# A change to a kernel

A Trainium2 kernel in Tile. Each change is traced through the code before it is run; then its result is given, and at the end why.

## The inputs

From the reference program:

~~~python
D_MODEL = 1024
BATCH = 1
SEQ = 256
DEPTH = 2
HEAD_DIM = 64
N_HEADS = D_MODEL // HEAD_DIM
N_MIXERS = 4
GROUP_HEADS = N_HEADS // N_MIXERS
GROUP_WIDTH = GROUP_HEADS * HEAD_DIM
D_FF = 4 * D_MODEL
NORM_EPS = 1e-6
Q_BLOCK = 128
NEG_INF = -1e30
FORCE = 1e30
TINY = 1e-30
N_BUCKETS = 32
MAX_DISTANCE = 128
N_BIAS_HEADS = 3 * GROUP_HEADS
MOBA_BLOCK = 256
MOBA_TOPK = 3
MOBA_Q_CHUNK = 64
NSA_KV_DIM = HEAD_DIM
CMP_LEN = 32
CMP_STRIDE = 16
CMP_HIDDEN = 256
SLC_LEN = 64
SLC_TOPN = 4
WINDOW = 512
DIFF_HALF = HEAD_DIM // 2
SPLIT_SIZES = ((GROUP_WIDTH,) * 3
               + (GROUP_WIDTH,) * 3
               + (GROUP_WIDTH,)
               + (NSA_KV_DIM,) * 6
               + (3 * GROUP_HEADS,)
               + (GROUP_WIDTH,) * 3)
D_IN = sum(SPLIT_SIZES)
kernel_name = "hybrid_sb_moba_nsa_diff_block"
_drawn_inputs = setup_inputs
def setup_inputs(seed: int = 0) -> dict:
    key = jax.random.key(seed)
    ks = jax.random.split(key, 17)
    f32 = jnp.float32
    def nrm(k, shape, scale):
        return jax.random.normal(k, shape, f32) * scale
    return {
        "x": nrm(ks[0], (BATCH, SEQ, D_MODEL), 1.0),
        "w_in": nrm(ks[1], (DEPTH, D_MODEL, D_IN), D_MODEL ** -0.5),
        "w_out": nrm(ks[2], (DEPTH, D_MODEL, D_MODEL), D_MODEL ** -0.5),
        "w_up": nrm(ks[3], (DEPTH, D_MODEL, D_FF), D_MODEL ** -0.5),
        "w_down": nrm(ks[4], (DEPTH, D_FF, D_MODEL), D_FF ** -0.5),
        "norm_attn": 1.0 + nrm(ks[5], (DEPTH, D_MODEL), 0.05),
        "norm_mlp": 1.0 + nrm(ks[6], (DEPTH, D_MODEL), 0.05),
        "cmp_pos_k": nrm(ks[7], (DEPTH, CMP_LEN, HEAD_DIM), 0.1),
        "cmp_pos_v": nrm(ks[8], (DEPTH, CMP_LEN, HEAD_DIM), 0.1),
        "cmp_k_w1": nrm(ks[9], (DEPTH, CMP_LEN * HEAD_DIM, CMP_HIDDEN), (CMP_LEN * HEAD_DIM) ** -0.5),
        "cmp_k_w2": nrm(ks[10], (DEPTH, CMP_HIDDEN, HEAD_DIM), CMP_HIDDEN ** -0.5),
        "cmp_v_w1": nrm(ks[11], (DEPTH, CMP_LEN * HEAD_DIM, CMP_HIDDEN), (CMP_LEN * HEAD_DIM) ** -0.5),
        "cmp_v_w2": nrm(ks[12], (DEPTH, CMP_HIDDEN, HEAD_DIM), CMP_HIDDEN ** -0.5),
        "diff_lambda": nrm(ks[13], (DEPTH, 4, DIFF_HALF), 0.1),
        "diff_subln": 1.0 + nrm(ks[14], (DEPTH, HEAD_DIM), 0.05),
        "rel_bias": nrm(ks[15], (N_BUCKETS, N_BIAS_HEADS), 0.2),
        "final_norm": 1.0 + nrm(ks[16], (D_MODEL,), 0.05),
    }
def setup_inputs(seed=0):
    import zlib
    import numpy as np
    out = dict(_drawn_inputs(seed))
    spreads = {}
    factors = {'cmp_pos_k': 27.529, 'cmp_pos_v': 3.232, 'diff_lambda': 11.904}
    for name, (base, spread) in spreads.items():
        noise = np.random.default_rng([zlib.crc32(name.encode()), seed]).standard_normal(out[name].shape)
        drawn = base * np.exp(spread * noise) if base else spread * noise
        out[name] = jnp.asarray(drawn.astype(out[name].dtype))
    for name, factor in factors.items():
        out[name] = (out[name] * factor).astype(out[name].dtype)
    return out
~~~

## The kernel

This version passes the check below. Parts that the changes do not touch are left out, as marked.

~~~python
# ... lines 1 to 4 stand in the diff
import concourse.tile as tile
from concourse import mybir
from concourse._compat import with_exitstack
F32 = mybir.dt.float32
F32R = mybir.dt.float32r
AF = mybir.ActivationFunctionType
ALU = mybir.AluOpType
PSUM = bass.MemoryType.PSUM
DEPTH = 2
D = 1024
# ... lines 15 to 24 stand in the diff
    GOFF[_n] = _o
    _o += 8 * _w
def _columns():
    start = np.cumsum([0] + [256] * 7 + [64] * 6 + [12] + [256] * 3)
    names = ("sbq sbk sbv mbq mbk mbv nsq kc vc ks vs kw vw g dfq dfk dfv").split()
    col = {n: np.arange(start[i], start[i + 1]) for i, n in enumerate(names)}
    cat = lambda *a: np.concatenate([col[n] for n in a])
    return {"nqk": cat("nsq", "ks", "kw", "kc", "vc"), "vg": cat("sbv", "vs", "vw", "g"),
            "sqk": cat("sbq", "sbk"), "dqk": cat("dfq", "dfk"), "v2": cat("dfv", "mbv"),
            "mqk": cat("mbq", "mbk")}
C_ID, C_TRI, C_BD, C_MSB, C_S, C_VAL, C_ONE = 0, 128, 256, 384, 640, 656, 658
C_N = 659
def _constants():
# ... lines 38 to 52 left out
    large = 16 + (np.log(nf / np.float32(16)) / np.float32(math.log(8.0)) * np.float32(16)).astype(np.int32)
    bucket = np.where(n < 16, n, np.minimum(large, 31))
    hot = np.zeros((32, 512), np.float32)
    hot[bucket, np.arange(512)] = 1.0
    rows = np.zeros((12, 513), np.float32)
    rows[:, :512] = np.where(dist < 0, NEG, 0.0)[None, :]
    rows[:8, 512] = 8.0
    rows[8:, 512] = math.sqrt(32.0)
# ... lines 61 to 67 stand in the diff
    cp = ctx.enter_context(tc.tile_pool(name="consts", bufs=1))
    wp = ctx.enter_context(tc.tile_pool(name="weights", bufs=1))
    ap = ctx.enter_context(tc.tile_pool(name="acts", bufs=1))
    pp = ctx.enter_context(tc.tile_pool(name="psum", bufs=1, space=PSUM))
    def ps_acc():
        return pp.tile([128, 512], F32, name="acc", tag="acc", bufs=4)
    def ps_att():
        return pp.tile([128, 512], F32, name="att", tag="att", bufs=3)
    def ps_av():
        return pp.tile([128, 512], F32, name="av", tag="av", bufs=1)
    def t2(dt=F32):
        return ap.tile([128, 512], dt, name="t2", tag="t2", bufs=10)
    def small(n, dt=F32):
        return ap.tile([128, n], dt, name=f"sm{n}", tag=f"sm{n}", bufs=8)
    def mm(o, a, b, start, stop):
        nc.tensor.matmul(o, a, b, start=start, stop=stop, skip_group_check=True)
    cnt = [0]
    def evac(o, i):
        cnt[0] += 1
        if cnt[0] % 2:
            nc.scalar.activation(o, i, AF.Copy)
        else:
            nc.vector.tensor_copy(o, i)
    def split(hi, lo, src):
        nc.scalar.activation(hi, src, AF.Copy)
        nc.vector.tensor_sub(lo, src, F(hi))
# ... lines 94 to 98 left out
    c = cp.tile([128, C_N], F32, name="cst")
# ... lines 100 to 102 left out
    ident = c[:, C_ID:C_ID + 128]
    idr = cp.tile([128, 128], F32R, name="idr")
    nc.vector.tensor_copy(idr, ident)
    msb = cp.tile([128, 256], F32R, name="msb")
    nc.vector.tensor_copy(msb, c[:, C_MSB:C_MSB + 256])
    negone = cp.tile([128, 128], F32, name="negone")
# ... lines 109 to 111 left out
    onecol = c[:, C_ONE:C_ONE + 1]
    Bt = cp.tile([128, 12, 256], F32, name="Bt")
    Bc = cp.tile([128, 2, 4, 16], F32, name="Bc")
    lam = cp.tile([128, DEPTH], F32, name="lam")
    gsub = cp.tile([128, DEPTH], F32, name="gsub")
    def setup_bias():
        tb = ap.tile([32, 12], F32, name="tb")
        nc.scalar.dma_start(tb, table)
        ht = t2()
        nc.scalar.dma_start(ht[:32], hot)
        rt = ap.tile([12, 513], F32, name="rt", tag="rt")
        nc.scalar.dma_start(rt, rows)
        p = ps_att()
        mm(p[:12], tb, ht[:32], True, True)
        vb = t2()
        nc.vector.scalar_tensor_tensor(vb[:12], p[:12], rt[:, 512:513], rt[:, :512], op0=ALU.mult, op1=ALU.add)
        scr = nc.dram_tensor("bias_scratch", (12, 512), F32).ap()
        nc.scalar.dma_start(scr, vb[:12])
        for g in range(6):
            hk = t2()
            nc.scalar.dma_start(hk.rearrange("p (h j) -> p h j", h=2),
                                bass.AP(tensor=scr.tensor, offset=scr.offset + 2 * g * 512,
                                        ap=[[1, 128], [512, 2], [1, 256]]))
            hs = hk.rearrange("p (h j) -> p h j", h=2)
            rev = bass.AP(tensor=hs.tensor, offset=hs.offset + 255, ap=[hs.ap[0], hs.ap[1], [-1, 256]])
            nc.vector.tensor_copy(Bt[:, 2 * g:2 * g + 2, :], rev)
        nc.vector.memset(Bc, 8.0 * NEG)
        nc.vector.tensor_copy(Bc[:, 1, :, 0:15], Bt[:, 4:8, 31:256:16])
        nc.vector.tensor_copy(Bc[:, 0, :, 0:7], Bt[:, 4:8, 159:256:16])
    def setup_small():
# ... lines 142 to 145 left out
        for l in range(DEPTH):
            for i in range(2):
                b = l * 128 + i * 64
                nc.vector.scalar_tensor_tensor(scr[:, :32], lv[:, b:b + 32], 1.0, lv[:, b + 32:b + 64],
                                               op0=ALU.mult, op1=ALU.mult, accum_out=d[:, 2 * l + i:2 * l + i + 1])
        e = small(4)
        nc.scalar.activation(e, d, AF.Exp)
        for l in range(DEPTH):
            li = 0.8 - 0.6 * math.exp(-0.3 * l)
            nc.vector.scalar_tensor_tensor(lam[:, l:l + 1], e[:, 2 * l:2 * l + 1], li,
                                           e[:, 2 * l + 1:2 * l + 2], op0=ALU.add, op1=ALU.subtract)
        sl = small(2)
        nc.scalar.dma_start(sl, subln)
# ... lines 159 to 173 stand in the diff
        for t in range(2):
            for k4 in range(2):
                p = ps_att()
                for kk in range(4):
                    k = 4 * k4 + kk
                    nc.tensor.transpose(p[:, kk * 128:(kk + 1) * 128], src[t][:, k * 128:(k + 1) * 128], ident)
                for kk in range(4):
                    k = 4 * k4 + kk
                    g = gn[:, gi, k:k + 1]
                    pk = p[:, kk * 128:(kk + 1) * 128]
                    h, lo = xh[:, k, t * 128:(t + 1) * 128], xl[:, k, t * 128:(t + 1) * 128]
# ... lines 185 to 194 left out
    def make_rstd(t):
        ms = meansq(t)
        r = small(1)
        nc.gpsimd.tensor_tensor(r, ms, half, op=ALU.pow)
        return r
    def normed():
        res = []
        for t in range(2):
            r = make_rstd(t)
            xn = ap.tile([128, D], F32, name="xn", tag="xn", bufs=2)
# ... lines 205 to 241 stand in the diff
        lo = ap.tile([128, 2, 256], F32R, name="qtl", tag="qt", bufs=14)
        hf, lf = (a.rearrange("p a b -> p (a b)") for a in (h, lo))
        if scale is None:
            split(hf, lf, p)
        else:
            nc.scalar.activation(hf, p, AF.Copy, scale=scale)
            nc.vector.scalar_tensor_tensor(lf, p, scale, F(hf), op0=ALU.mult, op1=ALU.subtract)
        return h, lo
    def mm3(o, a, b, start=True, stop=True):
        mm(o, a[0], b[0], start, False)
        mm(o, a[0], b[1], False, False)
        mm(o, a[1], b[0], False, stop)
    def view(pr, f):
        return f(pr[0]), f(pr[1])
    def soft_scores(p, P, bias, scale, nm, sm):
        nc.vector.tensor_tensor_reduce(out=P, in0=p, in1=bias, scale=-scale, scalar=3e38,
                                       op0=ALU.add, op1=ALU.min, accum_out=nm)
        nc.scalar.activation(P, P, AF.Exp, bias=nm, scale=-1.0, accum_out=sm)
    def pt_blocks(P):
        p = ps_att()
        nc.tensor.transpose(p[:, 0:128], P[:, 256:384], ident)
        nc.tensor.transpose(p[:, 128:256], P[:, 0:128], ident)
        nc.tensor.transpose(p[:, 256:384], P[:, 128:256], ident)
        o = t2()
        evac(o[:, :384], p[:, :384])
        return o
    def av(oT, hh, PT, v0, v1, start, stop):
        o = oT[64 * hh:64 * hh + 64]
        mm(o[:, 0:256], v0, PT[:, 0:256], start, False)
        mm(o[:, 128:256], v1, PT[:, 256:384], False, stop)
    def to_mix(src):
        h = ap.tile([128, 256], F32R, name="mixh", tag="mix", bufs=16)
        lo = ap.tile([128, 256], F32R, name="mixl", tag="mix", bufs=16)
# ... lines 275 to 289 stand in the diff
        nc.vector.reciprocal(r, r)
        return r
    def head(pr, h, w=64):
# ... lines 293 to 341 stand in the diff
            nc.scalar.activation(y, v, AF.Ln)
            nc.scalar.activation(y, y, AF.Exp, scale=-0.5)
            w = t2()
            nc.vector.tensor_mul(w[:, :256], y, y)
            nc.vector.scalar_tensor_tensor(w[:, :256], w[:, :256], -0.5, v, op0=ALU.mult, op1=ALU.mult)
            nc.vector.scalar_tensor_tensor(y, w[:, :256], 1.5, y, op0=ALU.add, op1=ALU.mult)
# ... lines 348 to 386 stand in the diff
        nc.scalar.dma_start(pst, pos[l])
        for kv in range(2):
            xm = ap.tile([128, 16, 2, 16], F32R, name="xm", tag="xm", bufs=2)
            for b in range(2):
                ps = pc[64 * kv:64 * kv + 64, b:b + 1]
                src = bass.AP(tensor=ps.tensor, offset=ps.offset, ap=[ps.ap[0], [2, 16], [16, 15]])
                xf = XF[64 * b:64 * b + 64, kv, :, 0:15]
                evac(xf, src)
# ... lines 395 to 411 stand in the diff
            for hc in range(2):
                mm(p[:, hc * 16:hc * 16 + 16], o[:32, hc * 128:(hc + 1) * 128], c[:32, C_S:C_S + 16], True, True)
            evac(Hd[:, kv * 32:(kv + 1) * 32], p[:, :32])
        H = Hd[:, :64].rearrange("p (a b) -> p a b", b=16)
        G = ap.tile([128, 4, 4, 32], F32, name="G", tag="G", bufs=1)
        nc.vector.memset(G, 0.0)
        Xh, U = t2(), t2()
        v3 = lambda a: a[:, :60].rearrange("p (a b) -> p a b", b=15)
        nc.vector.tensor_add(v3(Xh), H[:, :, 0:15], H[:, :, 15:16].to_broadcast([128, 4, 15]))
# ... lines 421 to 431 left out
        w2 = ap.tile([128, 2, 2, 64], F32, name="w2", tag="w2", bufs=2)
# ... lines 433 to 439 left out
        for i in range(2):
            r = slice(64 * i, 64 * i + 64)
            split(KC[0][r, i], KC[1][r, i], p[r, 0:16])
        p = ps_att()
        for hc in range(2):
            mm(p[:, 0:64], G[:, 2 + hc].rearrange("p a b -> p (a b)"), w2[:, 1, hc], hc == 0, hc == 1)
        VC = ap.tile([128, 64], F32, name="VC", tag="VC", bufs=2)
        evac(VC, p[:, 0:64])
        return VC
    Pc = cp.tile([128, 2, 4, 32], F32, name="Pc")
    nc.vector.memset(Pc, 0.0)
# ... lines 451 to 457 stand in the diff
            r, o = slice(64 * b, 64 * b + 64), slice(64 - 64 * b, 128 - 64 * b)
# ... lines 459 to 523 stand in the diff
        for t in range(2):
            nc.scalar.activation(Vs[:, t], acc[t][:, 0:256], AF.Copy)
            nc.vector.tensor_copy(Vn[:, t], acc[t][:, 256:384])
# ... lines 527 to 563 stand in the diff
    def mlp(l):
        xh, xl = make_xT(2 * l + 1, [xs[:, t] for t in range(2)])
        r2 = [small(1), small(1)]
        for t in range(2):
            nc.vector.reciprocal(r2[t], meansq(t))
# ... lines 569 to 575 stand in the diff
                    mm(o, hi[:, ks], xh[:, k], c2 == 0 and k == 0, False)
                    mm(o, hi[:, ks], xl[:, k], False, False)
                    mm(o, lo[:, ks], xh[:, k], False, k == 7)
            r, s = t2(), t2()
# ... lines 580 to 599 stand in the diff
            down(j, h)
            h = nxt
        for t in range(2):
            for f in range(2):
                sl = xs[:, t, f * 512:(f + 1) * 512]
                nc.vector.scalar_tensor_tensor(sl, acc[t][f], r2[t], sl, op0=ALU.mult, op1=ALU.add)
    for l in range(DEPTH):
        mix = attention(l, make_xT(2 * l, normed()))
        out_proj(l, mix)
        mlp(l)
    fn = wp.tile([128, 2048], F32, name="wraw", tag="wraw", bufs=3)
    nc.sync.dma_start(fn[:, :D], fnorm.to_broadcast([128, D]))
    ov = out.rearrange("b (t p) d -> p (b t) d", p=128)
    for t in range(2):
# ... lines 614 to 619 stand in the diff
    w = a["w_in"].reshape(DEPTH, 8, 128, D_IN).transpose(0, 2, 1, 3)
    w_in = np.concatenate([w[..., col[n]].reshape(DEPTH, 128, -1) for n, _ in GROUPS], axis=2)
    w_up = a["w_up"].reshape(DEPTH, 8, 128, 16, 2, 128).transpose(0, 3, 2, 4, 1, 5).reshape(DEPTH, 16, 128, 2048)
    w_down = a["w_down"].reshape(DEPTH, 16, 2, 128, D).transpose(0, 1, 3, 2, 4).reshape(DEPTH, 16, 128, 2048)
    w_out = a["w_out"].reshape(DEPTH, 4, 2, 128, D).transpose(0, 1, 3, 2, 4).reshape(DEPTH, 4, 128, 2048)
    cols = lambda g: g.reshape(DEPTH, 8, 128).transpose(2, 0, 1)
    gains = np.stack([cols(a["norm_attn"]), cols(a["norm_mlp"])], axis=2).reshape(128, 2 * DEPTH, 8)
    pos = np.stack([a[f"cmp_pos_{n}"].reshape(DEPTH, 16, 128).transpose(0, 2, 1) for n in "kv"], axis=2)
    cw1 = np.stack([a[f"cmp_{n}_w1"].reshape(DEPTH, 16, 128, 256).transpose(0, 2, 1, 3).reshape(DEPTH, 128, 4096)
                    for n in "kv"], axis=1)
    cw2 = np.stack([a[f"cmp_{n}_w2"].reshape(DEPTH, 2, 128, 64).transpose(0, 2, 1, 3) for n in "kv"], axis=2)
    subln = np.concatenate([a["diff_subln"]] * 2, axis=1).T
    cst, hot, rows = _constants()
# ... lines 633 to 636 left out
def kernel(**inputs):
# ... lines 638 to 643 left out
    for name, v in layout(inputs):
        v = np.ascontiguousarray(v)
        arrays[f"in_{name}_dram"] = v
        args.append(nc.dram_tensor(f"in_{name}_dram", v.shape, _mybir.dt.from_np(v.dtype),
                                   kind="ExternalInput").ap())
    args.append(nc.dram_tensor("out_0_dram", (1, SEQ, D), _mybir.dt.float32, kind="ExternalOutput").ap())
# ... lines 650 to 653 left out
~~~

## The check

Each version is built for the chip and then run in the instruction-level simulator with its race detector on. The run must end, and the outputs must be finite and agree with the reference within bounds. A version can fail by a data race, a semaphore race, a deadlock, NaN or inf, wrong values, a read of memory that it has not written, or a refusal by the build. The simulator fills memory that was never written with NaN and refuses most reads of bytes that still belong to an earlier tile. Tile gives a tile its slot at its first write; tiles of one tag take their slots in the order in which the code first writes them, while other ready work may be reordered; a deadlock over slots is found when the kernel is built.

## Change 1, to the kernel above

~~~diff
--- before.py
+++ after.py
@@ -1,4 +1,5 @@
 import math
+from collections import deque
 from contextlib import ExitStack
 import numpy as np
 import concourse.bass as bass
@@ -15,10 +16,14 @@
 SEQ = 256
 D_IN = 2956
 EPS = 1e-6
+ACTIVE = 3
+AHEAD = 2
+SHARE = 1.3
+POOL_SHARE = 3
 TINY = 1e-30
 NEG = -1e30
 N_CMP = 15
-GROUPS = (("vg", 396), ("nqk", 512), ("sqk", 512), ("dqk", 512), ("v2", 512), ("mqk", 512))
+GROUPS = (("vg", 396), ("sqk", 512), ("nqk", 512), ("dqk", 512), ("v2", 512), ("mqk", 512))
 GOFF = {}
 _o = 0
 for _n, _w in GROUPS:
@@ -61,7 +66,7 @@
     return c, hot, rows
 @with_exitstack
 def trunk(ctx: ExitStack, tc: tile.TileContext, x, w_in, w_out, w_up, w_down, gains, pos, cw1, cw2,
-          lamv, subln, table, fnorm, cst, hot, rows, out, dbg=None):
+          lamv, subln, table, fnorm, cst, hot, rows, out, dbg=None, fin=None):
     nc = tc.nc
     R = lambda ap: ap.bitcast(F32R)
     F = lambda ap: ap.bitcast(F32)
@@ -159,15 +164,50 @@
         for l in range(DEPTH):
             li = 0.8 - 0.6 * math.exp(-0.3 * l)
             nc.vector.tensor_scalar_mul(gsub[:, l:l + 1], sl[:, l:l + 1], 1.0 - li)
-    def wstream(src, n, parts):
-        raw = wp.tile([128, 2048], F32, name="wraw", tag="wraw", bufs=3)
-        nc.sync.dma_start(raw[:, :n], src)
-        m = n // parts
-        for i in range(parts):
+    n_parts = [0]
+    class Weights:
+        def __init__(self, src, n, parts, share=POOL_SHARE):
+            self.src, self.n, self.m, self.raw, self.share = src, n, n // parts, None, share
+        def load(self):
+            if self.raw is None:
+                self.raw = wp.tile([128, 2048], F32, name="wraw", tag="wraw", bufs=3)
+                nc.sync.dma_start(self.raw[:, :self.n], self.src)
+            return self.raw
+        def part(self, i):
+            raw = self.load()
             hi = wp.tile([128, 1024], F32R, name="whi", tag="whi", bufs=4)
             lo = wp.tile([128, 1024], F32R, name="wlo", tag="wlo", bufs=4)
-            split(hi[:, :m], lo[:, :m], raw[:, i * m:(i + 1) * m])
-            yield hi, lo
+            src = raw[:, i * self.m:(i + 1) * self.m]
+            nc.scalar.activation(hi[:, :self.m], src, AF.Copy)
+            n_parts[0] += 1
+            eng = nc.gpsimd if self.share and n_parts[0] % self.share == 0 else nc.vector
+            eng.tensor_sub(lo[:, :self.m], src, F(hi[:, :self.m]))
+            return hi, lo
+    queue = deque()
+    credit = [0.0]
+    def advance(c):
+        credit[0] += c
+        while credit[0] > 0 and queue:
+            g = queue.popleft()
+            cost = next(g, None)
+            if cost is None:
+                continue
+            credit[0] -= cost
+            queue.insert(min(len(queue), ACTIVE - 1), g)
+        if not queue:
+            credit[0] = 0.0
+    def drain(done):
+        while queue and not done():
+            advance(0.5)
+    def run_steps(steps):
+        steps = list(steps)
+        ready = deque()
+        for i, (w, part, use, cost) in enumerate(steps):
+            while len(ready) < AHEAD and i + len(ready) < len(steps):
+                w2, p2 = steps[i + len(ready)][:2]
+                ready.append(w2.part(p2))
+            use(*ready.popleft())
+            advance(cost * SHARE)
     def make_xT(gi, src):
         xh = ap.tile([128, 8, 256], F32R, name="xh", tag="xh", bufs=1)
         xl = ap.tile([128, 8, 256], F32R, name="xl", tag="xl", bufs=1)
@@ -205,37 +245,32 @@
             nc.vector.tensor_scalar_mul(xn, xs[:, t], r)
             res.append(xn)
         return res
-    def wgroup(l, name):
-        n = dict(GROUPS)[name]
-        o = GOFF[name]
-        k = 0
-        for piece in range(2):
-            for hi, lo in wstream(w_in[l, :, o + piece * 4 * n:o + (piece + 1) * 4 * n], 4 * n, 2):
-                for kk in range(2):
-                    yield k, hi[:, kk * n:(kk + 1) * n], lo[:, kk * n:(kk + 1) * n]
-                    k += 1
-    def proj_tok(l, name, xT):
+    def proj(l, name, xT, tok):
         n = dict(GROUPS)[name]
         xh, xl = xT
         acc = [ps_acc(), ps_acc()]
-        ws = list(wgroup(l, name))
-        for k, wh, wl in ws:
-            for t in range(2):
-                sl = slice(t * 128, (t + 1) * 128)
-                mm(acc[t][:, :n], xh[:, k, sl], wh, k == 0, False)
-                mm(acc[t][:, :n], xl[:, k, sl], wh, False, False)
-                mm(acc[t][:, :n], xh[:, k, sl], wl, False, k == 7)
-        return acc
-    def proj_cols(l, name, xT):
-        xh, xl = xT
-        acc = [ps_acc(), ps_acc()]
-        for k, wh, wl in wgroup(l, name):
-            for b in range(4):
-                o = acc[b // 2][:, (b % 2) * 256:(b % 2 + 1) * 256]
-                bs = slice(b * 128, (b + 1) * 128)
-                mm(o, wh[:, bs], xh[:, k], k == 0 and b % 2 == 0, False)
-                mm(o, wh[:, bs], xl[:, k], False, False)
-                mm(o, wl[:, bs], xh[:, k], False, k == 7)
+        o = GOFF[name]
+        def use(k0):
+            def f(hi, lo):
+                for kk in range(2):
+                    k = k0 + kk
+                    wh, wl = hi[:, kk * n:(kk + 1) * n], lo[:, kk * n:(kk + 1) * n]
+                    if tok:
+                        for t in range(2):
+                            sl = slice(t * 128, (t + 1) * 128)
+                            mm(acc[t][:, :n], xh[:, k, sl], wh, k == 0, False)
+                            mm(acc[t][:, :n], xh[:, k, sl], wl, False, False)
+                            mm(acc[t][:, :n], xl[:, k, sl], wh, False, k == 7)
+                        continue
+                    for b in range(4):
+                        o = acc[b // 2][:, (b % 2) * 256:(b % 2 + 1) * 256]
+                        bs = slice(b * 128, (b + 1) * 128)
+                        mm(o, wh[:, bs], xh[:, k], k == 0 and b % 2 == 0, False)
+                        mm(o, wh[:, bs], xl[:, k], False, False)
+                        mm(o, wl[:, bs], xh[:, k], False, k == 7)
+            return f
+        ws = [Weights(w_in[l, :, o + i * 4 * n:o + (i + 1) * 4 * n], 4 * n, 2) for i in range(2)]
+        run_steps((ws[i // 2], i % 2, use(2 * i), 2.6 * n / 512) for i in range(4))
         return acc
     def parts(p, scale=None):
         h = ap.tile([128, 2, 256], F32R, name="qth", tag="qt", bufs=14)
@@ -275,15 +310,14 @@
         nc.scalar.activation(h, src, AF.Copy)
         nc.vector.tensor_sub(lo, src, F(h))
         return h, lo
-    def softmax_head(q, k, bias_h, scale):
+    def softmax_head(p, bias_h, scale, P, nm, sm):
+        soft_scores(p[:, 0:256], P[:, 0:256], Bt[:, bias_h, :], scale, nm[:, 1:2], sm[:, 1:2])
+        soft_scores(p[:, 256:384], P[:, 256:384], Bt[:, bias_h, 128:256], scale, nm[:, 0:1], sm[:, 0:1])
+    def scores(q, k):
         p = ps_att()
         for o, sl, n in ((0, slice(128, 256), 256), (256, slice(0, 128), 128)):
             mm3(p[:, o:o + n], view(q, lambda a: a[:, sl]), view(k, lambda a: a[:, :n]))
-        P = t2()
-        nm, sm = small(2), small(2)
-        soft_scores(p[:, 0:256], P[:, 0:256], Bt[:, bias_h, :], scale, nm[:, 1:2], sm[:, 1:2])
-        soft_scores(p[:, 256:384], P[:, 256:384], Bt[:, bias_h, 128:256], scale, nm[:, 0:1], sm[:, 0:1])
-        return P, sm
+        return p
     def recip(sm, n):
         r = small(n)
         nc.vector.tensor_scalar_max(r, sm, TINY)
@@ -293,49 +327,63 @@
         n = 128 // w
         r = slice(w * (h % n), w * (h % n) + w)
         return view(pr, lambda a: a[r, h // n])
-    def moba(q, k, V):
-        res = []
-        for pr in range(2):
-            oT = None
-            for i in range(2):
-                h = 2 * pr + i
-                P, sm = softmax_head(head(q, h), head(k, h), h, 0.125)
-                r = recip(sm, 2)
-                nc.vector.tensor_scalar_mul(P[:, 0:256], P[:, 0:256], r[:, 1:2])
-                nc.vector.tensor_scalar_mul(P[:, 256:384], P[:, 256:384], r[:, 0:1])
-                PT = pt_blocks(P)
-                if oT is None:
-                    oT = ps_av()
-                av(oT, i, PT, V[:, 0, 256 + 64 * h:256 + 64 * h + 64], V[:, 1, 256 + 64 * h:256 + 64 * h + 64],
-                   True, True)
-            res.append(to_mix(oT[:, :256]))
-        return res
-    def diff(q, k, V, l):
-        res = []
-        for pr in range(2):
-            oT = None
-            for i in range(2):
-                h = 2 * pr + i
-                sm, nm = small(4), small(4)
-                Ps = []
-                for j in range(2):
-                    P, sj = softmax_head(head(q, 2 * h + j, 32), head(k, 2 * h + j, 32), 8 + h, 32 ** -0.5)
-                    nc.vector.tensor_copy(sm[:, 2 * j:2 * j + 2], sj)
-                    Ps.append(P)
-                r = recip(sm, 4)
-                nc.vector.tensor_scalar_mul(r[:, 2:4], r[:, 2:4], lam[:, l:l + 1])
-                for t, o, n in ((1, 0, 256), (0, 256, 128)):
-                    nc.vector.tensor_scalar_mul(Ps[1][:, o:o + n], Ps[1][:, o:o + n], r[:, 2 + t:3 + t])
-                    nc.vector.scalar_tensor_tensor(Ps[0][:, o:o + n], Ps[0][:, o:o + n], r[:, t:t + 1],
-                                                   Ps[1][:, o:o + n], op0=ALU.mult, op1=ALU.subtract)
-                PT = pt_blocks(Ps[0])
-                if oT is None:
-                    oT = ps_av()
-                av(oT, i, PT, V[:, 0, 64 * h:64 * h + 64], V[:, 1, 64 * h:64 * h + 64], True, True)
+    class Out:
+        def __init__(self, finish=None):
+            self.mix, self.oT, self.left, self.finish = [None, None], [None, None], [2, 2], finish
+        def psum(self, pr):
+            if self.oT[pr] is None:
+                self.oT[pr] = ps_av()
+            return self.oT[pr]
+        def done(self, pr):
+            self.left[pr] -= 1
+            return self.left[pr] == 0
+    def moba(q, k, V, out):
+        def unit(h):
+            pr, i = h // 2, h % 2
+            p = scores(head(q, h), head(k, h))
+            yield 0.65
+            P, nm, sm = t2(), small(2), small(2)
+            softmax_head(p, h, 0.125, P, nm, sm)
+            r = recip(sm, 2)
+            nc.vector.tensor_scalar_mul(P[:, 0:256], P[:, 0:256], r[:, 1:2])
+            nc.vector.tensor_scalar_mul(P[:, 256:384], P[:, 256:384], r[:, 0:1])
+            yield 0.0
+            PT = pt_blocks(P)
+            yield 0.32
+            c0 = 256 + 64 * h
+            av(out.psum(pr), i, PT, V[:, 0, c0:c0 + 64], V[:, 1, c0:c0 + 64], True, True)
+            if out.done(pr):
+                out.mix[pr] = to_mix(out.oT[pr][:, :256])
+            yield 0.65
+        queue.extend(unit(h) for h in range(4))
+    def diff(q, k, V, l, out):
+        def unit(h):
+            pr, i = h // 2, h % 2
+            p = [scores(head(q, 2 * h + j, 32), head(k, 2 * h + j, 32)) for j in range(2)]
+            yield 1.3
+            sm, nm = small(4), small(4)
+            Ps = [t2(), t2()]
+            for j in range(2):
+                softmax_head(p[j], 8 + h, 32 ** -0.5, Ps[j], nm[:, 2 * j:2 * j + 2], sm[:, 2 * j:2 * j + 2])
+            r = recip(sm, 4)
+            nc.vector.tensor_scalar_mul(r[:, 2:4], r[:, 2:4], lam[:, l:l + 1])
+            for t, o, n in ((1, 0, 256), (0, 256, 128)):
+                nc.vector.tensor_scalar_mul(Ps[1][:, o:o + n], Ps[1][:, o:o + n], r[:, 2 + t:3 + t])
+                nc.vector.scalar_tensor_tensor(Ps[0][:, o:o + n], Ps[0][:, o:o + n], r[:, t:t + 1],
+                                               Ps[1][:, o:o + n], op0=ALU.mult, op1=ALU.subtract)
+            yield 0.0
+            PT = pt_blocks(Ps[0])
+            yield 0.32
+            av(out.psum(pr), i, PT, V[:, 0, 64 * h:64 * h + 64], V[:, 1, 64 * h:64 * h + 64], True, True)
+            yield 0.65
+            if not out.done(pr):
+                return
+            oT = out.oT[pr]
             sq = t2()
             nc.scalar.activation(sq[:, :256], oT[:, :256], AF.Square)
             mp = ps_att()
             mm(mp[:, :256], c[:, C_BD:C_BD + 128], sq[:, :256], True, True)
+            yield 0.43
             rs = t2()
             nc.vector.tensor_scalar_add(rs[:, :256], mp[:, :256], EPS)
             v, y = rs[:, :256], rs[:, 256:512]
@@ -348,39 +396,40 @@
             on = t2()
             nc.vector.scalar_tensor_tensor(on[:, :256], oT[:, :256], gsub[:, l:l + 1], y,
                                            op0=ALU.mult, op1=ALU.mult)
-            res.append(to_mix(on[:, :256]))
-        return res
-    def stick(q, k, V):
-        res = []
+            out.mix[pr] = to_mix(on[:, :256])
+            yield 0.0
+        queue.extend(unit(h) for h in range(4))
+    def stick(q, k, V, out):
         two = lambda a: a.rearrange("p (b c) -> p b c", c=256)[:, :, 0:128]
-        for pr in range(2):
-            oT = None
-            for i in range(2):
-                h = 2 * pr + i
-                qh, kh = head(q, h), head(k, h)
-                p = ps_att()
-                mm3(two(p), view(kh, lambda a: a[:, 0:128]),
-                    view(qh, lambda a: a.rearrange("p (b c) -> p b c", b=2)), True, False)
-                mm3(p[:, 128:256], view(kh, lambda a: a[:, 128:256]), view(qh, lambda a: a[:, 128:256]), False, False)
-                mm(p[:, 0:256], idr, msb, False, False)
-                a = t2()
-                nc.scalar.activation(a[:, :384], p[:, :384], AF.Abs)
-                nc.scalar.activation(a[:, :384], a[:, :384], AF.Exp, scale=-1.0)
-                nc.scalar.activation(a[:, :384], a[:, :384], AF.Ln, bias=onecol)
-                sp = t2()
-                nc.vector.scalar_tensor_tensor(sp[:, :384], p[:, :384], 0.0, a[:, :384], op0=ALU.max, op1=ALU.add)
-                mm(p[:, 0:384], c[:, C_TRI:C_TRI + 128], sp[:, :384], False, False)
-                mm(p[:, 256:384], negone, sp[:, 128:256], False, True)
-                A = t2()
-                nc.scalar.activation(A[:, :384], p[:, :384], AF.Exp)
-                if oT is None:
-                    oT = ps_av()
-                o = oT[64 * i:64 * i + 64]
-                mm(o[:, 0:256].rearrange("p (b c) -> p b c", b=2), V[:, 0, 64 * h:64 * h + 64], two(A), True, False)
-                mm(o[:, 128:256], V[:, 1, 64 * h:64 * h + 64], A[:, 128:256], False, True)
-            res.append(to_mix(oT[:, :256]))
-        return res
-    def compress(l, pc):
+        def unit(h):
+            pr, i = h // 2, h % 2
+            qh, kh = head(q, h), head(k, h)
+            p = ps_att()
+            mm3(two(p), view(kh, lambda a: a[:, 0:128]),
+                view(qh, lambda a: a.rearrange("p (b c) -> p b c", b=2)), True, False)
+            mm3(p[:, 128:256], view(kh, lambda a: a[:, 128:256]), view(qh, lambda a: a[:, 128:256]), False, False)
+            mm(p[:, 0:256], idr, msb, False, False)
+            yield 0.76
+            a = t2()
+            nc.scalar.activation(a[:, :384], p[:, :384], AF.Abs)
+            nc.scalar.activation(a[:, :384], a[:, :384], AF.Exp, scale=-1.0)
+            nc.scalar.activation(a[:, :384], a[:, :384], AF.Ln, bias=onecol)
+            sp = t2()
+            nc.vector.scalar_tensor_tensor(sp[:, :384], p[:, :384], 0.0, a[:, :384], op0=ALU.max, op1=ALU.add)
+            yield 0.0
+            mm(p[:, 0:384], c[:, C_TRI:C_TRI + 128], sp[:, :384], False, False)
+            mm(p[:, 256:384], negone, sp[:, 128:256], False, True)
+            A = t2()
+            nc.scalar.activation(A[:, :384], p[:, :384], AF.Exp)
+            yield 0.86
+            o = out.psum(pr)[64 * i:64 * i + 64]
+            mm(o[:, 0:256].rearrange("p (b c) -> p b c", b=2), V[:, 0, 64 * h:64 * h + 64], two(A), True, False)
+            mm(o[:, 128:256], V[:, 1, 64 * h:64 * h + 64], A[:, 128:256], False, True)
+            if out.done(pr):
+                out.mix[pr] = to_mix(out.oT[pr][:, :256])
+            yield 0.65
+        queue.extend(unit(h) for h in range(4))
+    def compress_in(l, pc):
         XM = []
         XF = ap.tile([128, 2, 16, 16], F32, name="XF", tag="t2", bufs=10)
         pst = ap.tile([128, 2, 16], F32, name="pst", tag="pst", bufs=2)
@@ -395,17 +444,20 @@
             nc.vector.tensor_copy(XF[:, kv, :, 15], pst[:, kv])
             split(xm[:, :, 0, :], xm[:, :, 1, :], XF[:, kv])
             XM.append(xm)
+        return XM
+    def compress(l, XM):
         Hd = t2()
         for kv in range(2):
-            acc = ps_av()
-            ic = 0
-            for piece in range(2):
-                for hi, lo in wstream(cw1[l, kv, :, piece * 2048:(piece + 1) * 2048], 2048, 2):
+            acc = ps_acc()
+            def use(i0):
+                def f(hi, lo):
                     for j in range(4):
-                        lhs = XM[kv][:, ic].rearrange("p a b -> p (a b)")
-                        mm(acc[:32, :256], lhs, hi[:, j * 256:(j + 1) * 256], ic == 0, False)
-                        mm(acc[:32, :256], lhs, lo[:, j * 256:(j + 1) * 256], False, ic == 15)
-                        ic += 1
+                        lhs = XM[kv][:, i0 + j].rearrange("p a b -> p (a b)")
+                        mm(acc[:32, :256], lhs, hi[:, j * 256:(j + 1) * 256], i0 + j == 0, False)
+                        mm(acc[:32, :256], lhs, lo[:, j * 256:(j + 1) * 256], False, i0 + j == 15)
+                return f
+            ws = [Weights(cw1[l, kv, :, i * 2048:(i + 1) * 2048], 2048, 2) for i in range(2)]
+            run_steps((ws[i // 2], i % 2, use(4 * i), 0.87) for i in range(4))
             o = t2()
             evac(o[:32, :256], acc[:32, :256])
             p = ps_att()
@@ -451,7 +503,7 @@
     KC = [cp.tile([128, 2, 16], F32R, name=f"KC{i}") for i in range(2)]
     for i in range(2):
         nc.vector.tensor_copy(KC[i], Pc[:, 0, 0, :].rearrange("p (a b) -> p a b", a=2))
-    def nsa(l, q, kp, V, gates):
+    def nsa(l, q, kp, V, gates, out):
         k = (ap.tile([128, 2, 256], F32R, name="nkh", tag="qt", bufs=14),
              ap.tile([128, 2, 256], F32R, name="nkl", tag="qt", bufs=14))
         for b in range(2):
@@ -459,65 +511,85 @@
             split(k[0][r, b], k[1][r, b], kp[r, 0:256])
             nc.scalar.activation(k[0][o, b], F(k[0][r, b]), AF.Copy)
             nc.vector.tensor_copy(k[1][o, b], F(k[1][r, b]))
-        VC = compress(l, kp[:, 256:512])
-        p = ps_att()
-        pv = p[:, 0:128].rearrange("p (t h c) -> p t h c", t=2, h=4)
-        for t in range(2):
-            for pr in range(2):
-                mm3(pv[:, t, 2 * pr:2 * pr + 2], view(q, lambda a: a[:, pr, t * 128:(t + 1) * 128]), KC)
-        S = t2()
-        s3 = S[:, 0:128].rearrange("p (a c) -> p a c", c=16)
-        nc.vector.tensor_add(S[:, 0:128], p[:, 0:128], Bc.rearrange("p t h c -> p (t h c)"))
-        mx, sm = small(8), small(8)
-        nc.vector.tensor_reduce(out=mx, in_=s3, op=ALU.max, axis=mybir.AxisListType.X)
-        nc.vector.tensor_tensor(s3, s3, mx.unsqueeze(2).to_broadcast([128, 8, 16]), op=ALU.subtract)
-        nc.scalar.activation(S[:, 0:128], S[:, 0:128], AF.Exp, scale=0.125)
-        nc.vector.tensor_reduce(out=sm, in_=s3, op=ALU.add, axis=mybir.AxisListType.X)
-        r = recip(sm, 8)
-        r3 = r.rearrange("p (t h) -> p t h", t=2)
-        nc.vector.tensor_mul(r3, r3, gates[:, :, 0:4])
-        nc.vector.tensor_mul(r3, r3, c[:, C_VAL:C_VAL + 2].unsqueeze(2).to_broadcast([128, 2, 4]))
-        nc.vector.tensor_tensor(Pc.rearrange("p t h c -> p (t h) c")[:, :, 0:16], s3,
-                                r.unsqueeze(2).to_broadcast([128, 8, 16]), op=ALU.mult)
-        p = ps_att()
-        for t in range(2):
-            nc.tensor.transpose(p[:, t * 128:(t + 1) * 128], Pc[:, t].rearrange("p h c -> p (h c)"), ident)
         PcT = ap.tile([128, 256], F32, name="PcT", tag="PcT", bufs=2)
-        evac(PcT, p[:, 0:256])
-        res = []
-        for pr in range(2):
-            oT = None
+        VC, compressed = [], []
+        def unit(h):
+            pr, i = h // 2, h % 2
+            rr = slice(64 * i, 64 * i + 64)
+            ps = []
+            for t, n in ((1, 256), (0, 128)):
+                p = ps_att()
+                o = p[:, 0:2 * n].rearrange("p (b c) -> p b c", b=2)
+                mm3(o, view(head(q, h), lambda a: a[:, t * 128:(t + 1) * 128]), view(k, lambda a: a[rr, :, 0:n]))
+                ps.append((t, n, o))
+            yield 1.0
+            sm, nm = small(4), small(4)
+            P = [t2(), t2()]
+            for t, n, o in ps:
+                for b in range(2):
+                    cc = 2 * t + b
+                    d = P[b][:, 0:256] if t else P[b][:, 256:384]
+                    soft_scores(o[:, b], d, Bt[:, 4 + h, 256 - n:256], 0.125, nm[:, cc:cc + 1], sm[:, cc:cc + 1])
+            r = recip(sm, 4)
+            nc.vector.tensor_mul(r.rearrange("p (t b) -> p t b", t=2), r.rearrange("p (t b) -> p t b", t=2),
+                                 gates[:, :, 4 + h:12:4])
+            for b in range(2):
+                nc.vector.tensor_scalar_mul(P[b][:, 0:256], P[b][:, 0:256], r[:, 2 + b:3 + b])
+                nc.vector.tensor_scalar_mul(P[b][:, 256:384], P[b][:, 256:384], r[:, b:b + 1])
+            yield 0.0
+            PT = [pt_blocks(P[b]) for b in range(2)]
+            yield 0.64
+            while not compressed:
+                yield 0.1
+            for b in range(2):
+                av(out.psum(pr), i, PT[b], V[:, 0, b * 64:b * 64 + 64], V[:, 1, b * 64:b * 64 + 64], b == 0, False)
+            yield 1.3
+            if out.done(pr):
+                finish(pr)
+            yield 0.0
+        def finish(pr):
             for i in range(2):
                 h = 2 * pr + i
-                sm, nm = small(4), small(4)
-                P = [t2(), t2()]
-                for t, n in ((1, 256), (0, 128)):
-                    p = ps_att()
-                    o = p[:, 0:2 * n].rearrange("p (b c) -> p b c", b=2)
-                    rr = slice(64 * i, 64 * i + 64)
-                    mm3(o, view(head(q, h), lambda a: a[:, t * 128:(t + 1) * 128]),
-                        view(k, lambda a: a[rr, :, 0:n]))
-                    for b in range(2):
-                        cc = 2 * t + b
-                        d = P[b][:, 0:256] if t else P[b][:, 256:384]
-                        soft_scores(o[:, b], d, Bt[:, 4 + h, 256 - n:256], 0.125, nm[:, cc:cc + 1], sm[:, cc:cc + 1])
-                r = recip(sm, 4)
-                nc.vector.tensor_mul(r.rearrange("p (t b) -> p t b", t=2), r.rearrange("p (t b) -> p t b", t=2),
-                                     gates[:, :, 4 + h:12:4])
-                if oT is None:
-                    oT = ps_av()
-                for b in range(2):
-                    nc.vector.tensor_scalar_mul(P[b][:, 0:256], P[b][:, 0:256], r[:, 2 + b:3 + b])
-                    nc.vector.tensor_scalar_mul(P[b][:, 256:384], P[b][:, 256:384], r[:, b:b + 1])
-                    PT = pt_blocks(P[b])
-                    av(oT, i, PT, V[:, 0, b * 64:b * 64 + 64], V[:, 1, b * 64:b * 64 + 64], b == 0, False)
-                mm(oT[64 * i:64 * i + 64, 0:256], VC[32 * h:32 * h + 32], PcT[32 * h:32 * h + 32], False, True)
-            res.append(to_mix(oT[:, :256]))
-        return res
+                mm(out.oT[pr][64 * i:64 * i + 64, 0:256], VC[0][32 * h:32 * h + 32], PcT[32 * h:32 * h + 32],
+                   False, True)
+            out.mix[pr] = to_mix(out.oT[pr][:, :256])
+            credit[0] -= 0.86
+        def cmp():
+            p = ps_att()
+            pv = p[:, 0:128].rearrange("p (t h c) -> p t h c", t=2, h=4)
+            for t in range(2):
+                for pr in range(2):
+                    mm3(pv[:, t, 2 * pr:2 * pr + 2], view(q, lambda a: a[:, pr, t * 128:(t + 1) * 128]), KC)
+            yield 1.3
+            S = t2()
+            s3 = S[:, 0:128].rearrange("p (a c) -> p a c", c=16)
+            nc.vector.tensor_add(S[:, 0:128], p[:, 0:128], Bc.rearrange("p t h c -> p (t h c)"))
+            mx, sm = small(8), small(8)
+            nc.vector.tensor_reduce(out=mx, in_=s3, op=ALU.max, axis=mybir.AxisListType.X)
+            nc.vector.tensor_tensor(s3, s3, mx.unsqueeze(2).to_broadcast([128, 8, 16]), op=ALU.subtract)
+            nc.scalar.activation(S[:, 0:128], S[:, 0:128], AF.Exp, scale=0.125)
+            nc.vector.tensor_reduce(out=sm, in_=s3, op=ALU.add, axis=mybir.AxisListType.X)
+            r = recip(sm, 8)
+            r3 = r.rearrange("p (t h) -> p t h", t=2)
+            nc.vector.tensor_mul(r3, r3, gates[:, :, 0:4])
+            nc.vector.tensor_mul(r3, r3, c[:, C_VAL:C_VAL + 2].unsqueeze(2).to_broadcast([128, 2, 4]))
+            nc.vector.tensor_tensor(Pc.rearrange("p t h c -> p (t h) c")[:, :, 0:16], s3,
+                                    r.unsqueeze(2).to_broadcast([128, 8, 16]), op=ALU.mult)
+            yield 0.0
+            p = ps_att()
+            for t in range(2):
+                nc.tensor.transpose(p[:, t * 128:(t + 1) * 128], Pc[:, t].rearrange("p h c -> p (h c)"), ident)
+            evac(PcT, p[:, 0:256])
+            yield 0.3
+            compressed.append(True)
+        queue.extend(unit(h) for h in range(4))
+        XM = compress_in(l, kp[:, 256:512])
+        def late():
+            VC.append(compress(l, XM))
+            queue.appendleft(cmp())
+        return late
     def attention(l, xT):
-        acc = proj_tok(l, "vg", xT)
-        if l == 0:
-            setup_bias()
+        acc = proj(l, "vg", xT, True)
         Vs = ap.tile([128, 2, 256], F32, name="Vs", tag="V", bufs=1)
         Vn = ap.tile([128, 2, 128], F32, name="Vn", tag="Vn", bufs=1)
         gates = ap.tile([128, 2, 12], F32, name="gates", tag="gates", bufs=2)
@@ -527,37 +599,49 @@
             nc.scalar.activation(gates[:, t], acc[t][:, 384:396], AF.Exp, scale=-1.0)
         nc.vector.tensor_scalar_add(gates, gates, 1.0)
         nc.vector.reciprocal(gates, gates)
-        mix = {}
-        acc = proj_cols(l, "nqk", xT)
-        mix["ns"] = nsa(l, parts(acc[0]), acc[1], Vn, gates)
+        mix = {n: Out() for n in ("ns", "sb", "df", "mb")}
+        acc = proj(l, "sqk", xT, False)
+        stick(parts(acc[0], 0.125), parts(acc[1]), Vs, mix["sb"])
+        if l == 0:
+            setup_bias()
+        acc = proj(l, "nqk", xT, False)
+        late = nsa(l, parts(acc[0]), acc[1], Vn, gates, mix["ns"])
         if l == 0:
             setup_small()
-        acc = proj_cols(l, "sqk", xT)
-        mix["sb"] = stick(parts(acc[0], 0.125), parts(acc[1]), Vs)
-        acc = proj_cols(l, "dqk", xT)
+        acc = proj(l, "dqk", xT, False)
         dq, dk = parts(acc[0]), parts(acc[1])
-        acc = proj_tok(l, "v2", xT)
+        late()
+        acc = proj(l, "v2", xT, True)
         V2 = ap.tile([128, 2, 512], F32, name="V2", tag="V2", bufs=1)
         for t in range(2):
             evac(V2[:, t], acc[t])
-        mix["df"] = diff(dq, dk, V2, l)
-        acc = proj_cols(l, "mqk", xT)
-        mix["mb"] = moba(parts(acc[0]), parts(acc[1]), V2)
+        diff(dq, dk, V2, l, mix["df"])
+        acc = proj(l, "mqk", xT, False)
+        moba(parts(acc[0]), parts(acc[1]), V2, mix["mb"])
         return mix
+    def mms(acc, lhs, w, first, last):
+        for t in range(2):
+            for f in range(2):
+                fs = slice(f * 512, (f + 1) * 512)
+                for i, ((h, lo), (wh, wl)) in enumerate(zip(lhs, w)):
+                    ts = slice(t * 128, (t + 1) * 128)
+                    mm(acc[t][f], h[:, ts], wh[:, fs], first and i == 0, False)
+                    mm(acc[t][f], h[:, ts], wl[:, fs], False, False)
+                    mm(acc[t][f], lo[:, ts], wh[:, fs], False, last and i == len(lhs) - 1)
     def out_proj(l, mix):
         acc = [[ps_acc() for _ in range(2)] for _ in range(2)]
-        order = [("ns", 2), ("sb", 0), ("df", 3), ("mb", 1)]
+        order = [("sb", 0), ("ns", 2), ("df", 3), ("mb", 1)]
         for n, (name, idx) in enumerate(order):
-            for i, (hi, lo) in enumerate(wstream(w_out[l, idx], 2048, 2)):
-                mh, ml = mix[name][i]
-                first, last = n == 0 and i == 0, n == 3 and i == 1
-                for t in range(2):
-                    ts = slice(t * 128, (t + 1) * 128)
-                    for f in range(2):
-                        fs = slice(f * 512, (f + 1) * 512)
-                        mm(acc[t][f], mh[:, ts], hi[:, fs], first, False)
-                        mm(acc[t][f], ml[:, ts], hi[:, fs], False, False)
-                        mm(acc[t][f], mh[:, ts], lo[:, fs], False, last)
+            w = Weights(w_out[l, idx], 2048, 2)
+            m = mix[name].mix
+            if n < 3:
+                for i in range(2):
+                    drain(lambda: m[i] is not None)
+                    mms(acc, [m[i]], [w.part(i)], n == 0 and i == 0, False)
+                    advance(2.6 * SHARE)
+            else:
+                drain(lambda: m[1] is not None)
+                mms(acc, m, [w.part(i) for i in range(2)], False, True)
         for t in range(2):
             for f in range(2):
                 nc.vector.tensor_add(xs[:, t, f * 512:(f + 1) * 512], acc[t][f], xs[:, t, f * 512:(f + 1) * 512])
@@ -569,7 +653,9 @@
         acc = [[ps_acc() for _ in range(2)] for _ in range(2)]
         def up(j):
             p = ps_att()
-            for c2, (hi, lo) in enumerate(wstream(w_up[l, j], 2048, 2)):
+            w = Weights(w_up[l, j], 2048, 2, 0)
+            for c2 in range(2):
+                hi, lo = w.part(c2)
                 o = p[:, c2 * 256:(c2 + 1) * 256]
                 for k in range(8):
                     ks = slice(k * 128, (k + 1) * 128)
@@ -580,20 +666,17 @@
             nc.scalar.activation(r, p, AF.Relu)
             nc.vector.scalar_tensor_tensor(s, p, 0.0, r, op0=ALU.max, op1=ALU.mult)
             hh, hl = t2(F32R), t2(F32R)
-            nc.scalar.activation(hh, s, AF.Copy)
-            nc.vector.tensor_sub(hl, s, F(hh))
+            split(hh, hl, s)
             return hh, hl
         def down(j, h):
-            hh, hl = h
-            for c2, (hi, lo) in enumerate(wstream(w_down[l, j], 2048, 2)):
-                first, last = j == 0 and c2 == 0, j == 15 and c2 == 1
-                for t in range(2):
-                    ts = slice(c2 * 256 + t * 128, c2 * 256 + (t + 1) * 128)
-                    for f in range(2):
-                        fs = slice(f * 512, (f + 1) * 512)
-                        mm(acc[t][f], hh[:, ts], hi[:, fs], first, False)
-                        mm(acc[t][f], hl[:, ts], hi[:, fs], False, False)
-                        mm(acc[t][f], hh[:, ts], lo[:, fs], False, last)
+            w = Weights(w_down[l, j], 2048, 2, 0)
+            lhs = [(h[0][:, i * 256:(i + 1) * 256], h[1][:, i * 256:(i + 1) * 256]) for i in range(2)]
+            ws = [w.part(i) for i in range(2)]
+            if j < 15:
+                for i in range(2):
+                    mms(acc, lhs[i:i + 1], ws[i:i + 1], j == 0 and i == 0, False)
+            else:
+                mms(acc, lhs, ws, False, True)
         h = up(0)
         for j in range(16):
             nxt = up(j + 1) if j < 15 else None
@@ -614,6 +697,8 @@
         o = wp.tile([128, 2048], F32, name="wraw", tag="wraw", bufs=3)
         nc.vector.scalar_tensor_tensor(o[:, :D], xs[:, t], make_rstd(t), fn[:, :D], op0=ALU.mult, op1=ALU.mult)
         nc.sync.dma_start(ov[:, t], o[:, :D])
+    if fin is not None:
+        fin()
 def layout(inputs):
     a = {k: np.asarray(v) for k, v in inputs.items()}
     col = _columns()
~~~

### Trace

1. Hunks in order.
 - Imports `deque`; adds constants ACTIVE=3, AHEAD=2, SHARE, POOL_SHARE.
 - GROUPS swaps "sqk" and "nqk", so GOFF changes.
 - `trunk` gains `fin=None`.
 - `wstream` becomes class `Weights` (wraw 3, whi 4, wlo 4); every third `lo` moves to GpSimd.
 - New `queue`, `advance`, `drain`, `run_steps`.
 - `proj_tok`/`proj_cols` merge into `proj` (acc, 4 banks).
 - `softmax_head` splits from `scores` (att, 3 banks).
 - `Out` holds the av tile (1 bank); moba, diff, stick and nsa become generators.
 - `compress` accumulates in acc instead of av.
 - `attention` is reordered; `mms` is new; `out_proj`, `up`, `down` are rewritten; `fin` is called at the end.

2. Offsets. Does swapping GROUPS misread `w_in`? `layout` concatenates `for n, _ in GROUPS` and GOFF sums `8 * _w` in that order, so sqk starts at 8·396=3168 in both. In `proj`, `o = GOFF[name]` is used by the `ws` line, while the `o = acc[...]` in `f` is local to `f`. For vg, 4n=1584 and m=792, two k-slices of 396. Steps i=0..3 use k0=0,2,4,6, so k runs 0..7, with start at k=0 and stop at k=7. All eight slices are covered.

3. `run_steps`. Trip i=0: ready gets parts 0 and 1 and uses part 0. Trip 1: ready holds part 1, i+len=2, so part 2 is added. Last trip: i=3, ready holds part 3, and 3+1<4 is false. At most two hi/lo pairs are pending in four slots. `load()` writes raw once, before both splits. No part is skipped or repeated.

4. GpSimd subtraction. `eng.tensor_sub(lo, src, F(hi))` has SBUF operands only, all 4-byte. The Trainium skill's PSUM page bars GpSimd from PSUM alone, and nothing here lies there. Tile waits on the ScalarE write of `hi`.

5. Scheduler. With queue [s0,s1,s2,s3], popping s0 and inserting at index 2 gives [s1,s2,s0,s3]: round robin over three, and s3 enters when s0 ends. A finished generator gives None and is not put back.

6. att, three slots. Sticks hold `p` over three stages: p0,p1,p2 fill the slots. Do they need another att tile to finish? Stage 2 and 3 take only t2 (`a`, `sp`, `A`), so each p is freed after the Exp into A. For nsa, one unit takes two att tiles, so three units queue six. n1b waits for n0a; n0a is freed by the two t=1 `soft_scores` writing P[0] and P[1], which read n0a only. For diff, d1b waits on d0a, freed by d0's `softmax_head`, which needs t2 only. The code places those readers later, but the later att tiles do not feed them; ready work can go ahead. No cycle.

7. av, one slot. Order of first writes: sb pr0, sb pr1, ns pr0, ns pr1, df pr0, and so on. In nsa after cmp ends the queue is [n0,n1,n2,n3]; n0 and n1 write pr0, then n2 emits its av to pr1 before `finish(0)`. Does `finish(0)` depend on n2? It needs VC[0], PcT and the pr0 tile, none from n2, so it is ready while n2 waits. For diff, d2's av to pr1 is emitted before d1's sq, mp and `on`. These need att and t2: d2 holds one PT, d3 at most two P and a PT, and sq, rs, w, on add four, under ten. Could d3's sq precede d1's `on` in tag order? d3 starts only when d0 ends, about when d1 emits sq, and d1's `on` comes on d1's next turn, long before d3's fourth stage. No.

8. Spinning units and t2. n0, n1, n2 reach `while not compressed` holding PT: 6 slots. compress then needs o (freed by its matmuls), Hd, Xh and U: 9. Lines 421 to 431 are not printed, so further t2 use there is unknown; one slot remains. cmp adds S after those are freed. `late` appends VC first, then `queue.appendleft(cmp())`: [cmp,n0,n1,n2,n3] becomes [n0,n1,cmp,n2,n3], so cmp keeps its turns and its fourth resume sets `compressed`. Each spin costs 0.1, so `advance` ends. `drain` in `out_proj` comes after `late`, so it ends too.

9. acc, four slots. compress takes one at a time after dqk's `parts` have evacuated. `out_proj` takes four; the units drained there use att, av and t2 only. kp is read by `split` and `compress_in` at the call itself, so nqk's bank frees.

10. PSUM bits. h0 writes partitions 0-63 and h1 64-127 of the av bank. The Trainium skill has `first_mm` clear the bank only on the quadrants written, so interleaved heads do not erase each other. Within `scores` the second start comes after the first region's group is complete. In `finish`, start=False adds onto columns that `av` wrote in the same half. Held stick tiles each own a bank.

11. qt, fourteen. sb 4, ns 4, df 4 make 12; mb's 4 wait for sb's release, which does not depend on mb. mix: 8 pairs, 16 slots. The generators' small tiles live within one stage each.

12. Values. moba and diff columns: sm 2j+1 belongs to t=1, matching r[:, 2+t]. nsa writes all four cc before `recip`. Bt and Bc are filled by `setup_bias` before nsa is queued; lam and gsub by `setup_small` before diff. In `mms`, start falls on the first product and stop on lo·wh of the last pair; `out_proj` calls it for seven groups covering all eight mix tiles. `mix[0]` of mb is set before `mix[1]`, since h1 runs ahead of h3. The lambdas in `drain` are evaluated within the same iteration.

13. Weighing. No certain fault was met. The riskiest new access is n2's av tile waiting on the single av slot before `finish(0)` is emitted; it closes because `mm(out.oT[pr]...)` there reads only VC, PcT and its own tile. Residual doubt is slot deadlock around t2 in unprinted lines. The forecast is a pass.

Verdict before the run: it passes the check (chance of passing: 81 in 100).

### Result

The version passed the check.

## Why change 1 passed

A near version read memory that it had not written, or went out of bounds:

~~~text
RuntimeError: Attempt to read data for sbuf tensor PcT_416 (id: 71) accessed memory that's uninitialized
~~~

From that version to this one (the hunks that bear on the fault; 11 others are left out):

~~~diff
--- before.py
+++ after.py
@@ -505,5 +513,5 @@
             nc.vector.tensor_copy(k[1][o, b], F(k[1][r, b]))
         PcT = ap.tile([128, 256], F32, name="PcT", tag="PcT", bufs=2)
-        VC = []
+        VC, compressed = [], []
         def unit(h):
             pr, i = h // 2, h % 2
@@ -532,14 +540,19 @@
             PT = [pt_blocks(P[b]) for b in range(2)]
             yield 0.64
+            while not compressed:
+                yield 0.1
             for b in range(2):
                 av(out.psum(pr), i, PT[b], V[:, 0, b * 64:b * 64 + 64], V[:, 1, b * 64:b * 64 + 64], b == 0, False)
             yield 1.3
             if out.done(pr):
-                for i in range(2):
-                    h = 2 * pr + i
-                    mm(out.oT[pr][64 * i:64 * i + 64, 0:256], VC[0][32 * h:32 * h + 32], PcT[32 * h:32 * h + 32],
-                       False, True)
-                out.mix[pr] = to_mix(out.oT[pr][:, :256])
-            yield 0.86
+                finish(pr)
+            yield 0.0
+        def finish(pr):
+            for i in range(2):
+                h = 2 * pr + i
+                mm(out.oT[pr][64 * i:64 * i + 64, 0:256], VC[0][32 * h:32 * h + 32], PcT[32 * h:32 * h + 32],
+                   False, True)
+            out.mix[pr] = to_mix(out.oT[pr][:, :256])
+            credit[0] -= 0.86
         def cmp():
             p = ps_att()
@@ -569,12 +582,13 @@
             evac(PcT, p[:, 0:256])
             yield 0.3
-        queue.extend(unit(h) for h in range(2))
-        VC.append(compress(l, kp[:, 256:512]))
-        queue.appendleft(cmp())
-        queue.extend(unit(h) for h in range(2, 4))
+            compressed.append(True)
+        queue.extend(unit(h) for h in range(4))
+        XM = compress_in(l, kp[:, 256:512])
+        def late():
+            VC.append(compress(l, XM))
+            queue.appendleft(cmp())
+        return late
     def attention(l, xT):
         acc = proj(l, "vg", xT, True)
-        if l == 0:
-            setup_bias()
         Vs = ap.tile([128, 2, 256], F32, name="Vs", tag="V", bufs=1)
         Vn = ap.tile([128, 2, 128], F32, name="Vn", tag="Vn", bufs=1)
~~~

The fragile place is `finish(pr)`, whose matmul reads `PcT[32 * h:32 * h + 32]` and `VC[0]`. Only `evac(PcT, p[:, 0:256])` in `cmp` writes PcT. Dependencies follow the order in which the generators emit instructions, so a read emitted before that write has no writer to wait on. The order is therefore the code's own duty.

In the near version `queue.extend(unit(h) for h in range(2))` preceded `compress`, and `cmp` was queued only afterwards. Heads 0 and 1 could run up to or past `av` meanwhile. `cmp` writes PcT only on its third resume, after `yield 1.3` and `yield 0.0`, while the rotation resumes units between. The second head of a pair could then pass `if out.done(pr):` first. The message names PcT as uninitialized, which fits; that heads 0 and 1 were the ones is likely. Reaching PcT also fits `VC` being filled by then.

Here every unit meets `while not compressed:` before its `av`. `compressed.append(True)` is emitted after the evacuation, and `late` fills `VC` before `queue.appendleft(cmp())`. So each `finish` follows both writes, whatever the credits. The 11 hunks left out may also shift the pacing; the guard does not depend on it.

On a chip. No chip run of this version is shown, and a pass in the simulator leaves that open.

The trace in hindsight. Step 8 came closest: it found that `VC` is appended first and that the fourth resume of `cmp` sets `compressed`. It used this for termination and never tied the flag to the PcT write. Step 13 ranked the av slot as riskiest instead, so the actual hazard is closed only implicitly.

False words: step 6, softmax_head "needs t2 only": in `diff` it also takes `sm, nm = small(4), small(4)`. Step 9, drained units "use att, av and t2 only": they also take `small` tiles and two `mix` tiles in each `to_mix`. Step 1, "every third `lo` moves to GpSimd": `up` and `down` pass a share of 0, so the MLP weights stay on the Vector engine. Step 11, "mb's 4 wait for sb's release": twelve of the fourteen qt slots are taken, so two of the four fit and only the other two have to wait. None of these changes the outcome.

Step 8's t2 count rested on left-out lines 421 to 431; the pass settles that slot doubt and the av-slot doubt for the build.

To carry over. When straight-line code becomes generators interleaved by a credit scheduler, check for each tile written in one generator and read in another that a flag or queue order, independent of the credits, puts the write's emission first.
